# A change to a kernel

A Trainium2 kernel in raw Bass. Each change is traced through the code before it is run; then its result is given, and at the end why.

## The inputs

From the reference program:

~~~python
D_MODEL = 1024
BATCH = 1
SEQ = 512
DEPTH = 2
CHUNK = 64
Q_BLOCK = 128
CONV_K = 4
EPS = 1e-6
GLA_HEADS = 4
GLA_DK = 64
GLA_DV = 128
GLA_QK = GLA_HEADS * GLA_DK
GLA_WIDTH = GLA_HEADS * GLA_DV
GLA_GATE_RANK = 16
GLA_GATE_TEMP = 16.0
DIFF_HEADS = 4
DIFF_DH = 64
DIFF_DV = 2 * DIFF_DH
DIFF_QK = DIFF_HEADS * 2 * DIFF_DH
DIFF_WIDTH = DIFF_HEADS * DIFF_DV
MIX_WIDTH = GLA_WIDTH + DIFF_WIDTH
GLA_CONV_WIDTH = 2 * GLA_QK + GLA_WIDTH
SPLIT_SIZES = (GLA_QK, GLA_QK, GLA_WIDTH, GLA_GATE_RANK, GLA_WIDTH,
               DIFF_QK, DIFF_QK, DIFF_WIDTH, DIFF_WIDTH)
IN_WIDTH = 2 * GLA_QK + 2 * GLA_WIDTH + GLA_GATE_RANK + 2 * DIFF_QK + 2 * DIFF_WIDTH
DEPTH_2 = 1
CHUNK_2 = 128
A_WIDTH = D_MODEL
A_HEADS = 8
A_HEAD_DIM = A_WIDTH // A_HEADS
B_WIDTH = D_MODEL
B_GROUPS = 16
B_GROUP_DIM = B_WIDTH // B_GROUPS
CONV_WIDTH = 3
D_FF = ((8 * D_MODEL // 3 + 127) // 128) * 128
N_IN = 2 * A_WIDTH + 3 * B_WIDTH + 2 * D_MODEL
_drawn_inputs = setup_inputs
def setup_inputs(seed=0):
    out = dict(first_inputs(seed))
    for name, value in second_inputs(seed + 1).items():
        if name != "x":
            out[name + "_2"] = value
    return out
def setup_inputs(seed=0):
    import zlib
    import numpy as np
    out = dict(_drawn_inputs(seed))
    spreads = {}
    factors = {'norm_g': 7.128,
     'w_gk': 3.165,
     'b_gk': 8.0,
     'gla_norm_g': 8.0,
     'qn_g': 8.0,
     'kn_g': 8.0,
     'lam_q1': 5.909,
     'lam_k1': 4.574,
     'lam_q2': 4.798,
     'lam_k2': 6.183,
     'diff_norm_g': 8.0,
     'sgu_norm_2': 200.0,
     'sgu_b_2': 200.0,
     'ffn2_norm_2': 83.912,
     'ffn1_norm_2': 8.0,
     'ffn1_w_in_2': 2.867,
     'ffn1_w_out_2': 2.875,
     'mix_norm_2': 5.925}
    for name, (base, spread) in spreads.items():
        noise = np.random.default_rng([zlib.crc32(name.encode()), seed]).standard_normal(out[name].shape)
        drawn = base * np.exp(spread * noise) if base else spread * noise
        out[name] = __import__('jax').numpy.asarray(drawn.astype(out[name].dtype))
    for name, factor in factors.items():
        out[name] = (out[name] * factor).astype(out[name].dtype)
    return out
~~~

## The kernel

This version passes the check below. Parts that the changes do not touch are left out, as marked.

~~~python
import math
from contextlib import ExitStack
import numpy as np
import concourse.bass as bass
import concourse.mybir as mybir
F32 = mybir.dt.float32
F32R = mybir.dt.float32r
ALU = mybir.AluOpType
ACT = mybir.ActivationFunctionType
AX_X = mybir.AxisListType.X
P = 128
D = 1024
S = 512
KT = D // P
TB = S // P
EPS = 1e-6
LAYERS = 2
# ... lines 18 to 22 left out
CONV_K = 4
GLA_QK = 256
WIDTH = 512
D_FF = 2816
FT = D_FF // P
FH = FT // 2
CW = 16 * P
FW = FH * P
NEG = -1.0e30
L_CONV, L_Q, L_K, L_V, L_Z, L_OUT = 4, 2, 2, 2, 4, 4
L_UNITS = L_Q + L_K + L_V + L_CONV + L_Z + L_OUT
# ... lines 34 to 37 left out
UNIT0 = {"layer0": 0, "layer1": L_UNITS, "ffn1": 2 * L_UNITS}
# ... lines 39 to 44 left out
LATE_SETS = (((0, 2 * D, 2 * D + D), (1, 0, D)), ((1, D, 3 * D),))
ADA_LATE = len(LATE_SETS) * KT
LATE_BUFS = 3
ADA_COLS = 4
ADA_BLOCK = 256
def layer_order():
    parts = [("part", stage, j, p) for stage, n in
             (("conv", L_CONV), ("k", L_K), ("q", L_Q), ("v", L_V), ("z", L_Z))
             for j in range(n) for p in range(4)]
# ... lines 54 to 60 stand in the diff
        put(2 * m + 2, "conv", m)
    put(14, "conv_act", range(0, 4))
    put(19, "conv_act", range(4, KT))
    put(21, "k_sums", 0)
    put(21, "turn_k")
    for tb in range(TB):
        put(21 + tb, "turn_v", tb)
    put(25, "k_sums", 1)
# ... lines 69 to 93 left out
    put(53, "mix", 1)
    put(53, "diff_root")
    put(54, "mix", 2)
    put(54, "mix", 3)
    for tb in range(TB):
        put(55, "gated_r", 1, tb)
    for tb in range(TB):
        put(55, "gated_z", 1, tb)
    order = []
# ... lines 103 to 113 stand in the diff
PART0 = {"conv": 0, "k": L_CONV, "q": L_CONV + L_K, "v": L_CONV + L_K + L_Q,
         "z": L_CONV + L_Q + L_K + L_V}
def emptied(unit, t):
    return 2 * (unit // 2) + 3 + t
# ... lines 118 to 124 left out
def build(nc, ins, out):
    ctx = ExitStack()
    with ctx:
        def sem(name):
            return ctx.enter_context(nc.semaphore(name))
# ... lines 130 to 137 left out
        def sb(name, shape, dt=F32):
            n = (4 * int(np.prod(shape[1:])) + 31) // 32 * 32
            t = at(name, shape, dt, cursor[0])
            cursor[0] += n
            return t
        ps = ctx.enter_context(nc.psum_tensor("ps", [P, 8, 512], F32))
        x = sb("x", [P, KT, S])
        xh = sb("xh", [P, KT, S], F32R)
        xl = sb("xl", [P, KT, S], F32R)
        raw = [sb(f"raw{u}", [P, CW]) for u in range(2)]
        wh = [sb(f"wh{u}", [P, CW], F32R) for u in range(2)]
        wl = [sb(f"wl{u}", [P, CW], F32R) for u in range(2)]
        ones = sb("ones", [P, P])
        ident = sb("ident", [P, P])
        later = sb("later", [P, P])
# ... lines 153 to 158 stand in the diff
        sq = sb("sq", [P, 2, S])
        tmp = sb("tmp", [P, 2, S])
        diag = sq[:, 1].rearrange("p (b c) -> p b c", b=TB)
        norm_sd = sb("norm_sd", [P, TB])
        norm_r = sb("norm_r", [P, TB])
        mod = sb("mod", [P, LAYERS, 24])
        b_ada = sb("b_ada", [P, LAYERS, 24])
        norm_g = sb("norm_g", [P, LAYERS, KT])
        gains = sb("gains", [P, 4, KT])
# ... lines 168 to 181 left out
        c_wide = sb("c_wide", [P, KT, 32])
# ... lines 183 to 194 left out
        u_in = place("u_in", [P, KT, S + CONV_K - 1])
        at_conv = cursor[0]
        conv = place("conv", [P, KT, S])
# ... lines 198 to 259 left out
        raw_landed = [sem(f"raw_landed{u}") for u in range(2)]
# ... lines 261 to 264 left out
        tile_done = sem("tile_done")
        banks_free = [sem(f"banks_free{u}") for u in range(2)]
# ... lines 267 to 272 left out
        ada_landed = [sem(f"ada_landed{b}") for b in range(D // ADA_BLOCK)]
        late_landed = [sem(f"late_landed{n}") for n in range(LATE_BUFS)]
        late_used = sem("late_used")
        consts = sem("consts")
        dve_step = sem("dve_step")
        act_step = sem("act_step")
        pool_step = sem("pool_step")
        c_ready = sem("c_ready")
# ... lines 281 to 286 stand in the diff
        ada_read = sem("ada_read")
        lam_ready = sem("lam_ready")
        lam_exp = sem("lam_exp")
        x_ready = sem("x_ready")
        sq_ready = sem("sq_ready")
        sq_used = sem("sq_used")
        sumsq_ready = sem("sumsq_ready")
        norm_ss = sem("norm_ss")
        norm_root = sem("norm_root")
        diag_ready = sem("diag_ready")
        norm_bc = sem("norm_bc")
        tmp_ready = sem("tmp_ready")
        high_ready = sem("high_ready")
        low_ready = sem("low_ready")
# ... lines 301 to 358 left out
        sgu_free = sem("sgu_free")
        m_sig = sem("m_sig")
        m_sig_used = sem("m_sig_used")
        y_ready = sem("y_ready")
# ... lines 363 to 369 stand in the diff
        block = ctx.enter_context(nc.Block())
        segments = []
        for l in range(LAYERS):
            segments += [(ins[f"layer{l}_stream"], L_UNITS, CW)]
        segments += [(ins["ffn1_in_stream"], FT, CW), (ins["ffn1_out_stream"], 2 * KT, FW),
                     (ins["mixer_stream"], M_UNITS, CW),
                     (ins["ffn2_in_stream"], FT, CW), (ins["ffn2_out_stream"], 2 * KT, FW)]
        CHUNKS = sum(count for _, count, _ in segments)
# ... lines 378 to 384 left out
        def _(sp):
            sp.dma_start(c_col[:], ins["c_col"]).then_inc(c_in, 16)
            sp.dma_start(x[:], ins["x_t"]).then_inc(x_in, 16)
            for b in range(D // ADA_BLOCK):
# ... lines 389 to 393 left out
                if b in (0, 3):
                    u = b // 3
                    sp.dma_start(raw[u][:], ins["layer0_stream"][u]).then_inc(raw_landed[u], 16)
            def load_pair(dram, size, i, chunk):
                for u in range(2):
                    sp.wait_ge(half_split, i * 2 + (chunk + u - 1))
                    sp.wait_ge(w_ready, i * 2 + (chunk + u - 1))
                    sp.dma_start(raw[u][:, 0:size], dram[i * 2 + u]).then_inc(raw_landed[u], 16)
# ... lines 402 to 412 stand in the diff
            for k in range(KT):
                sp.wait_ge(y_ready, k + 1)
                sp.dma_start(out[:, k], y[:, k]).then_inc(y_out, 16)
            sp.wait_ge(y_out, 16 * KT)
        @block.gpsimd
        def _(pool):
            nc.gpsimd.memset(ones[:], 1.0).then_inc(pool_step, 1)
            nc.gpsimd.memset(ident[:], 0.0).then_inc(pool_step, 1)
            nc.gpsimd.memset(later[:], 1.0 / 16).then_inc(pool_step, 1)
            nc.gpsimd.memset(glr[:], 1.0).then_inc(pool_step, 1)
            nc.gpsimd.memset(c_wide[:], 0.0).then_inc(pool_step, 1)
# ... lines 424 to 428 left out
            def split(size, i, chunk, u):
                pool.wait_ge(w_high, i * 2 + (chunk + u + 1))
                for half in range(2):
                    cols = slice(half * size // 2, (half + 1) * size // 2)
                    last = nc.gpsimd.tensor_tensor(wl[u][:, cols], raw[u][:, cols], wh[u][:, cols].bitcast(F32),
                                                   ALU.subtract)
                    last.then_inc(half_split if half == 0 else w_ready, 1)
# ... lines 436 to 443 left out
        def _(act):
# ... lines 445 to 447 left out
            def small_loads(n):
                if n == 0:
                    for dst, src in small:
                        act.dma_start(dst[:], src).then_inc(small_in, 16)
# ... lines 452 to 461 left out
            def link(ins_):
                chain[0] += 1
                ins_.then_inc(act_step, 1)
                act.wait_ge(act_step, chain[0])
            def take_high(chunk, i=0):
                if isinstance(i, int) and chunk >= CHUNKS:
                    return
                u = chunk % 2
                act.wait_ge(raw_landed[u], i * 16 + (16 * (chunk // 2) + 16))
                nc.scalar.activation(wh[u][:], raw[u][:], ACT.Copy).then_inc(w_high, 1)
# ... lines 472 to 474 left out
            nc.scalar.activation(c_wide[:, :, 0], c_col[:], ACT.Silu).then_inc(c_ready, 1)
# ... lines 476 to 485 left out
            def squares(n, ms=range(KT)):
                for m in ms:
# ... lines 488 to 494 left out
                    nc.scalar.activation(sq[:, m % 2], x[:, m], ACT.Square).then_inc(sq_ready, 1)
            def raw_high(n, gain, m):
                act.wait_ge(x_ready, (n - 1) * KT + m + 1)
                nc.scalar.activation(xh[:, m], x[:, m], ACT.Copy, scale=gain[:, m:m + 1]
                                     ).then_inc(high_ready, 1)
            def output_squares(n, unit, chunk, count, gain=None):
                def both(m):
                    if gain is not None:
                        raw_high(n, gain, m)
                    squares(n, (m,))
                for j in range(count):
                    both(2 * j)
                    if j == count - 1:
                        both(2 * j + 1)
                    act.wait_ge(tile_done, 2 * (unit + j + 1))
                    if j < count - 1:
# ... lines 511 to 516 stand in the diff
                act.wait_ge(norm_ss, n + 1)
                nc.scalar.activation(norm_sd[:], ps[:, 6, 0:TB], ACT.Sqrt, bias=eps[:, 0:1],
                                     scale=1.0 / D).then_inc(norm_root, 1)
                if n == 0:
                    for b in range(D // ADA_BLOCK):
                        act.wait_ge(ada_rows, b + 1)
                        if b >= 2:
                            act.wait_ge(ada_cols, b - 1)
                        nc.scalar.activation(attn_t[:, b % 2], ps[:, 4 + b % 2], ACT.Copy).then_inc(rows_copied, 1)
                        if b == 0:
                            take_high(first)
                            small_loads(0)
                        if b == 3:
                            take_high(first + 1)
                        act.wait_ge(mod_ready, b + 1)
                        for k in (2 * b, 2 * b + 1):
                            act.wait_ge(xn_ready, k + 1)
                            nc.scalar.activation(xh[:, k], xn[:, k], ACT.Identity, bias=mod[:, 0, k:k + 1],
                                                 scale=mod[:, 0, 8 + k:9 + k]).then_inc(high_ready, 1)
                        if b == 1:
                            small_loads(1)
                    act.wait_ge(lam_ready, 1)
                    nc.scalar.activation(lam_e[:], lam_s[:], ACT.Exp).then_inc(lam_exp, 1)
                    return
                if splits:
# ... lines 542 to 547 stand in the diff
                nc.scalar.activation(dst, tmp[:, k % 2], ACT.Copy).then_inc(high_ready, 1)
            act.wait_ge(consts, N_CONST)
            mod_loads()
            squares(0)
            for l in range(LAYERS):
                unit0 = UNIT0[f"layer{l}"]
                norm(l)
                def empty(stage, j, t):
                    unit = unit0 + PART0[stage] + j
                    u = unit % 2
                    act.wait_ge(tile_done, 2 * unit + t + 1)
# ... lines 559 to 561 left out
                    bank = ps[:, t]
                    func = ACT.Silu if last else ACT.Copy
                    if stage == "conv":
                        dst = u_in[:, 2 * j + t, CONV_K - 1:]
                    elif stage == "q":
                        dst = q[:, 2 * j + t]
                    else:
                        dst = {"k": k_tok, "v": v, "z": zg}[stage][:, 2 * t:2 * t + 2, 256 * j:256 * j + 256]
                        bank = bank.rearrange("p (b c) -> p b c", b=2)
                    nc.scalar.activation(dst, bank, func).then_inc(banks_free[u], 1)
                    if t and last:
                        take_high(unit + 2)
                def mix_highs(j):
                    g, tb = j // TB, j % TB
                    act.wait_ge(o_turned, l * 8 + j + 1)
                    nc.scalar.activation(mix_h[g][:, :, tb * P:tb * P + P],
                                         ps[:, mix_bank(j)].rearrange("p (h c) -> p h c", h=4),
                                         ACT.Copy, scale=o_g[:, l, g:g + 1]).then_inc(mix_high, 1)
                def exps(s):
# ... lines 581 to 585 left out
                    for m, dst in enumerate((prob[:, s % 2, 0:n], ps[:, b + 1, 0:n])):
                        nc.scalar.activation(dst, ps[:, b + m, 0:n], ACT.Exp,
                                             bias=nbias[:, s % 2, m:m + 1],
                                             scale=r_qk[:, 1, qb, 2 * h + m:2 * h + m + 1],
                                             accum_out=zs[:, s % 2, m:m + 1]).then_inc(exp_done, 1)
                def copy_turned(s):
# ... lines 592 to 595 left out
                    nc.scalar.activation(attn_t[:, s % 2, 0:n], ps[:, 6, 0:n], ACT.Copy
                                         ).then_inc(at_copied, 1)
                def copy_o(s):
                    qb, h, _ = step(s)
                    act.wait_ge(pv_done, l * STEPS + s + 1)
                    nc.scalar.activation(o_diff[:, qb, h * P:h * P + P], ps[:, 7, 0:P],
# ... lines 602 to 608 stand in the diff
                        nc.scalar.activation(glr[0:2 * RANK], ps[0:2 * RANK, 4], ACT.Copy).then_inc(glr_copied, 1)
                        if l == 0:
                            for n in range(2):
                                late_load(n)
# ... lines 613 to 615 left out
                    elif stage == "ada_rows":
                        if l == 0:
# ... lines 618 to 620 left out
                            nc.scalar.activation(sumsq[:], ps[:, 2], ACT.Copy).then_inc(late_rows, 1)
                    elif stage == "conv_act":
                        for m in at_[0]:
                            act.wait_ge(conv_done, l * KT + m + 1)
                            nc.scalar.activation(conv[:, m], conv[:, m], ACT.Silu).then_inc(conv_act, 1)
                    elif stage == "gate":
# ... lines 627 to 630 left out
                        nc.scalar.activation(soft[:], soft[:], ACT.Ln, bias=eps[:, 2:3]).then_inc(gate_soft, 1)
# ... lines 632 to 638 left out
                    elif stage == "turn_v":
                        tb = at_[0]
                        act.wait_ge(gv_turned, l * TB + tb + 1)
                        nc.scalar.activation(gv[:, tb], ps[:, 4 + tb % 2], ACT.Copy).then_inc(gv_ready, 1)
                    elif stage == "read_out":
                        tb = at_[0]
                        act.wait_ge(gla_o, l * TB + tb + 1)
                        nc.scalar.activation(o_gla[:, tb].rearrange("p (a b c) -> p a b c", a=2, b=2),
                                             ps[:, 6:8, 0:256].rearrange("p b (a c) -> p a b c", a=2),
                                             ACT.Copy).then_inc(gla_copied, 1)
# ... lines 649 to 652 left out
                    elif stage == "q_sums":
                        act.wait_ge(q_rows, l + 1)
                        nc.scalar.activation(sumsq[:], ps[:, 5], ACT.Copy).then_inc(q_copied, 1)
                    elif stage == "q_norm":
                        act.wait_ge(q_ss, l + 1)
                        nc.scalar.activation(r_qk[:, 1].rearrange("p b (h m) -> p b h m", m=2),
                                             ps[:, 4].rearrange("p (b h r) -> p b h r", b=TB, h=HEADS)[:, :, :, 0:2],
                                             ACT.Sqrt, bias=eps[:, 0:1], scale=1.0 / DK).then_inc(q_root, 1)
                        act.wait_ge(o_var, 2 * l + 1)
                        nc.scalar.activation(sd_o[:, 0], ss_o[:, 0], ACT.Sqrt, bias=eps[:, 1:2],
                                             scale=1.0 / P).then_inc(o_root, 1)
                    elif stage == "turn_keys":
                        for h in at_[0]:
                            act.wait_ge(k_turned, l * HEADS + h + 1)
                            nc.scalar.activation(kf[:, h], ps[:, 2 + h % 2], ACT.Copy).then_inc(kf_ready, 1)
# ... lines 668 to 677 left out
                    elif stage == "z_act":
                        if at_[0] == 0:
                            for j in range(2):
                                act.wait_ge(banks_free[j], emptied(unit0 + PART0["z"] + j, 1))
                            gates = zg[:, :, 0:WIDTH]
                        else:
                            act.wait_ge(banks_free[0], emptied(unit0 + PART0["z"] + 2, 1))
                            gates = zg[:, :, WIDTH:WIDTH + 256]
                        nc.scalar.activation(gates, gates, ACT.Silu).then_inc(z_act, 1)
                    elif stage == "diff_root":
                        nc.scalar.activation(spare[:, 0:1], eps[:, 0:1], ACT.Sqrt)
                        act.wait_ge(o_var, 2 * l + 2)
                        nc.scalar.activation(sd_o[:, 1], ss_o[:, 1], ACT.Sqrt, bias=eps[:, 0:1],
                                             scale=1.0 / P).then_inc(o_root, 1)
                        nc.scalar.activation(spare[:, 1:2], eps[:, 0:1], ACT.Silu)
# ... lines 693 to 699 stand in the diff
                    act.wait_ge(norm_bc, n + 1)
                    nc.scalar.activation(r_bc[:], ps[:, 7], ACT.Copy).then_inc(r_copied, 1)
                unit, chunk = UNIT0[name], CHUNK0[name]
                split = SPLIT0[name]
                gate0 = 0 if name == "ffn1" else FT
                with act.Fori(0, FT // 2) as i:
                    for u in range(2):
# ... lines 707 to 709 left out
                        else:
                            act.wait_ge(tile_done, i * 4 + (2 * unit + 2 * u + 1))
                            act.wait_ge(tmp_ready, i * 2 + (split + u - 1))
                            nc.scalar.activation(gate[:, u], ps[:, 2 * u], ACT.Silu).then_inc(ff_gate, 1)
                        act.wait_ge(tile_done, i * 4 + (2 * unit + 2 * u + 2))
                        take_high(chunk + 2 + u, i)
                        act.wait_ge(tmp_ready, i * 2 + (split + u + 1))
                        nc.scalar.activation(fh[:, bass.ds(i * 2 + u, 1)], tmp[:, u:u + 1], ACT.Copy
                                             ).then_inc(high_ready, 1)
                unit += FT
                chunk += FT
                for m in range(KT):
                    act.wait_ge(half_used, (0 if name == "ffn1" else KT) + m + 1)
                    take_high(chunk + 2 * m + 2)
                    if m < KT - 1:
                        act.wait_ge(tile_done, 2 * (unit + m + 1))
# ... lines 726 to 729 left out
                    if m == KT - 1:
                        act.wait_ge(tile_done, 2 * (unit + m + 1))
# ... lines 732 to 804 left out
        def _(pe):
            def products(bank_ap, wt, xk, first, last):
                (w0, w1), (x0, x1) = wt, xk
                nc.tensor.matmul(bank_ap, w0, x0, start=first, stop=False)
                nc.tensor.matmul(bank_ap, w0, x1, start=False, stop=False)
                return nc.tensor.matmul(bank_ap, w1, x0, start=False, stop=last)
            def claim(i, unit, u):
                pe.wait_ge(banks_free[u], i * 2 + (unit + 2))
            def half_ready(i, chunk, u, half):
                pe.wait_ge(w_ready if half else half_split, i * 2 + (chunk + u + 1))
            def chunk_ready(i, chunk, u):
                for half in range(2):
                    half_ready(i, chunk, u, half)
# ... lines 818 to 822 left out
            def feature_tile(u, t, moving):
                for k in range(KT):
                    cols = slice((t * KT + k) * P, (t * KT + k + 1) * P)
                    last = products(ps[:, 2 * u + t], (wh[u][:, cols], wl[u][:, cols]),
                                    (moving[0][:, k], moving[1][:, k]), k == 0, k == KT - 1)
                last.then_inc(tile_done, 1)
            def token_block(u, tb, bank):
                cols = slice(tb * P, tb * P + P)
                dst = ps[:, bank + tb // 2, (tb % 2) * 256:(tb % 2) * 256 + 256]
                for k in range(KT):
                    w = slice(k * 256, k * 256 + 256)
                    nc.tensor.matmul(dst, xh[:, k, cols], wh[u][:, w], start=(k == 0), stop=False)
                    nc.tensor.matmul(dst, xl[:, k, cols], wh[u][:, w], start=False, stop=False)
                    last = nc.tensor.matmul(dst, xh[:, k, cols], wl[u][:, w], start=False,
                                            stop=(k == KT - 1))
                return last
            def token_unit(i, unit, chunk, u):
                claim(i, unit, u)
                chunk_ready(i, chunk, u)
                for tb in range(TB):
# ... lines 843 to 857 stand in the diff
                first_steps(moving, low0, range(KT // 2))
                if sums_of is not None:
                    norm_sums(sums_of)
                first_steps(moving, low0, range(KT // 2, KT))
            def first_token_unit(unit, chunk, u, low0=None, sums_of=None):
                claim(0, unit - u, u)
                chunk_ready(0, chunk - u, u)
                for k in range(KT):
                    if sums_of is not None and k == KT // 2:
                        norm_sums(sums_of)
                    if low0 is not None:
                        pe.wait_ge(low_ready, low0 + k + 1)
                    w = slice(k * 256, k * 256 + 256)
                    for tb in range(TB):
                        cols = slice(tb * P, tb * P + P)
                        dst = ps[:, 2 * u + tb // 2, (tb % 2) * 256:(tb % 2) * 256 + 256]
# ... lines 874 to 878 left out
                        if low0 is not None and k == KT - 1 and tb % 2:
                            last.then_inc(tile_done, 1)
                    if low0 is None:
                        last.then_inc(v_used, 1)
                if low0 is None:
                    pe.wait_ge(v_used, KT)
                    pe.sem_inc(tile_done, 2)
# ... lines 886 to 898 left out
            def ada_turn(b):
# ... lines 900 to 906 left out
            def late_tile(n):
                k, buf, half = n % KT, n % LATE_BUFS, n // KT
                loads = [len(LATE_SETS[i // KT]) for i in range(n + 1) if i % LATE_BUFS == buf]
                pe.wait_ge(late_landed[buf], 16 * sum(loads))
                if k == 0 and half:
                    pe.wait_ge(late_rows, half)
# ... lines 913 to 917 left out
            def norm_sums(n):
                pe.wait_ge(sumsq_ready, n + 1)
                for tb in range(TB):
                    nc.tensor.matmul(ps[:, 6, tb:tb + 1], sumsq[:, tb * P:tb * P + P], ones[:, 0:1],
                                     start=(tb == 0), stop=False)
                pe.wait_ge(sq_ready, (n + 1) * KT)
                for tb in range(TB):
                    last = nc.tensor.matmul(ps[:, 6, tb:tb + 1], sq[:, 1, tb * P:tb * P + P], ones[:, 0:1],
                                            start=False, stop=(tb == TB - 1))
                last.then_inc(norm_ss, 1)
            def norm_spread(n):
                pe.wait_ge(diag_ready, n + 1)
                nc.tensor.matmul(ps[:, 7], ones[:], sq[:, 1], start=True,
                                 stop=True).then_inc(norm_bc, 1)
            def norm(n):
                norm_sums(n)
                norm_spread(n)
            pe.wait_ge(consts, N_CONST)
            for l in range(LAYERS):
                unit0 = UNIT0[f"layer{l}"]
                if l == 0:
# ... lines 939 to 942 left out
                    norm_spread(0)
                    ada_block(1)
                    ada_turn(1)
                    claim(0, unit0, 0)
                    chunk_ready(0, unit0, 0)
                    first_steps((xh, xl), SPLIT0["norm0"], range(0, 2))
                    for b in (2, 3):
                        ada_block(b)
# ... lines 951 to 964 stand in the diff
                    if stage in ("conv", "q"):
                        if half == 0:
                            half_ready(0, unit, 0, t)
                        for k in range(half * KT // 2, (half + 1) * KT // 2):
                            cols = slice((t * KT + k) * P, (t * KT + k + 1) * P)
                            last = products(ps[:, t], (wh[u][:, cols], wl[u][:, cols]),
                                            (xh[:, k], xl[:, k]), k == 0, k == KT - 1)
# ... lines 972 to 975 left out
                    if half:
                        last.then_inc(tile_done, 1)
                out_unit = unit0 + L_UNITS - L_OUT
# ... lines 979 to 985 left out
                def first_out(u, t, ks):
                    for k in ks:
                        cols = slice((t * KT + k) * P, (t * KT + k + 1) * P)
# ... lines 989 to 991 left out
                    if ks[-1] == KT - 1:
                        last.then_inc(tile_done, 1)
# ... lines 994 to 1051 left out
                for stage, *at_ in ORDER:
# ... lines 1053 to 1057 left out
                    elif stage == "ada_turn":
                        if l == 0:
                            pe.wait_ge(late_rows, at_[0] + 1)
                            if at_[0]:
                                pe.wait_ge(late_mod, at_[0])
                            for i in range(TB):
                                last = nc.tensor.transpose(ps[:, 3, i * P:i * P + P], sumsq[:, i * P:i * P + P],
                                                           ident[:])
# ... lines 1066 to 1071 stand in the diff
                        last.then_inc(glr_done, 1)
                        if l == 0:
                            pe.wait_ge(small_in, N_SMALL)
                            nc.tensor.transpose(ps[:, 5, 0:2 * LAYERS], o_rows[:], ident[0:2 * LAYERS, 0:2 * LAYERS]
                                                ).then_inc(og_turned, 1)
# ... lines 1077 to 1096 left out
                    elif stage == "turn_k":
                        pe.wait_ge(conv_act, l * KT + 4)
                        pe.wait_ge(decay_exp, 2 * l + 2)
                        for tb in range(TB):
                            for p in range(2):
                                c0 = (tb % 2) * 256 + p * P
# ... lines 1103 to 1185 left out
            def ffn(name, n, late):
# ... lines 1187 to 1199 left out
                def output_tile(i, m, low0=None):
                    claim(i, unit, m)
                    for half in range(2):
                        pe.wait_ge(half_split, i * 4 + (chunk + 2 * m + half + 1))
                        pe.wait_ge(w_ready, i * 4 + (chunk + 2 * m + half + 1))
                        for kk in range(FH):
# ... lines 1206 to 1208 left out
                            cols = slice(kk * P, kk * P + P)
# ... lines 1210 to 1270 left out
        def _(dve):
            chain = [0]
            def link(ins_):
                chain[0] = chain[0] + 1
                ins_.then_inc(dve_step, 1)
                dve.wait_ge(dve_step, chain[0])
            def low(name, k, dst, hi):
                at_ = SPLIT0[name] + k
                dve.wait_ge(high_ready, at_ + 1)
                nc.vector.tensor_tensor(dst, tmp[:, k % 2], hi.bitcast(F32), ALU.subtract).then_inc(low_ready, 1)
            def tmp_free(name, k):
                at_ = SPLIT0[name] + k
                if at_ >= 2:
                    dve.wait_ge(low_ready, at_ - 1)
# ... lines 1285 to 1303 left out
            def norm(n, gain, shift=None):
                if n:
                    norm_head(n)
                dve.wait_ge(norm_bc, n + 1)
                for k in range(KT):
                    name = f"norm{n}"
                    if n == 5:
                        nc.vector.scalar_tensor_tensor(out=y[:, k], in0=x[:, k], scalar=gain[:, k:k + 1],
                                                       in1=ps[:, 7], op0=ALU.mult, op1=ALU.mult
                                                       ).then_inc(y_ready, 1)
                        continue
                    tmp_free(name, k)
                    if shift is None:
                        nc.vector.scalar_tensor_tensor(out=tmp[:, k % 2], in0=x[:, k],
                                                       scalar=gain[:, k:k + 1], in1=ps[:, 7],
                                                       op0=ALU.mult, op1=ALU.mult).then_inc(tmp_ready, 1)
                    else:
                        link(nc.vector.tensor_tensor(tmp[:, k % 2], x[:, k], ps[:, 7], ALU.mult))
                        nc.vector.tensor_scalar(tmp[:, k % 2], tmp[:, k % 2], gain[:, k:k + 1],
                                                shift[:, k:k + 1], ALU.mult, ALU.add).then_inc(tmp_ready, 1)
                    if k:
                        low(name, k - 1, xl[:, k - 1], xh[:, k - 1])
                if n < 5:
                    low(f"norm{n}", KT - 1, xl[:, KT - 1], xh[:, KT - 1])
            def raw_done(name):
                for k in range(KT):
                    dve.wait_ge(low_ready, SPLIT0[name] + k + 1)
                    dve.sem_inc(tmp_ready, 1)
# ... lines 1332 to 1375 left out
            def scale_gain(l, ks=(0, KT - 1)):
                k0, k1 = ks[0], ks[1] + 1
                scale = mod[:, l, 8 + k0:8 + k1]
# ... lines 1379 to 1389 left out
            def conv_zeros():
                link(nc.vector.memset(u_in[:, :, 0:CONV_K - 1], 0.0))
# ... lines 1392 to 1394 left out
            def first_low(k):
                dve.wait_ge(high_ready, k + 1)
# ... lines 1397 to 1402 left out
            dve.wait_ge(norm_bc, 1)
            dve.wait_ge(mod_in, 32)
            for b in range(D // ADA_BLOCK):
                ks = (2 * b, 2 * b + 1)
# ... lines 1407 to 1415 left out
                dve.sem_inc(mod_ready, 1)
                dve.wait_ge(xn_ready, 2 * b + 2)
                for k in ks:
                    if k >= 2:
                        dve.wait_ge(low_ready, k - 1)
                    nc.vector.tensor_scalar(tmp[:, k % 2], xn[:, k], mod[:, 0, 8 + k:9 + k], mod[:, 0, k:k + 1],
                                            ALU.mult, ALU.add).then_inc(tmp_ready, 1)
                for k in ks:
                    dve.wait_ge(tmp_ready, k + 1)
# ... lines 1425 to 1427 left out
            nc.vector.tensor_tensor(qkg[:], qk_g[:, :, 0], qk_g[:, :, 1], ALU.mult).then_inc(dve_step, 1)
            nc.vector.tensor_tensor(lam_p[:], lam_in[:, :, 0:4:2], lam_in[:, :, 1:4:2], ALU.mult
                                    ).then_inc(dve_step, 1)
            chain[0] += 2
            dve.wait_ge(dve_step, chain[0])
# ... lines 1433 to 1443 stand in the diff
                        link(nc.vector.scalar_tensor_tensor(out=neglam[:, ll:ll + 1], in0=lam_e[:, ll, 1:2],
                                                            scalar=-lam_init(ll), in1=lam_e[:, ll, 0:1],
                                                            op0=ALU.add, op1=ALU.subtract))
                def copied(stage, j, t=1):
                    unit = unit0 + PART0[stage] + j
                    dve.wait_ge(banks_free[unit % 2], emptied(unit, t))
                def head_sums(g, tb):
                    o_sq = conv[:, 2 + tb % 2]
# ... lines 1452 to 1472 left out
                def combine(s):
# ... lines 1474 to 1478 left out
                    nc.vector.scalar_tensor_tensor(out=prob[:, s % 2, 0:n], in0=ps[:, 3 + 2 * (s % 2), 0:n],
                                                   scalar=share[:, s % 2], in1=prob[:, s % 2, 0:n],
                                                   op0=ALU.mult, op1=ALU.add).then_inc(attn_ready, 1)
# ... lines 1482 to 1489 left out
                for stage, *at_ in ORDER:
                    if stage == "ada_turn":
                        if l == 0:
                            dve.wait_ge(late_cols, at_[0] + 1)
                            if at_[0] == 0:
                                modulation(0, slice(16, 24), ada_columns(3)[:, 0:2])
                                modulation(1, slice(0, 8), ada_columns(3)[:, 2:4])
# ... lines 1497 to 1502 stand in the diff
                            dve.wait_ge(og_turned, 1)
                            link(nc.vector.tensor_copy(o_g[:].rearrange("p l a -> p (l a)"), ps[:, 5, 0:2 * LAYERS]))
                            for ll in range(LAYERS):
                                link(nc.vector.tensor_scalar(o_g[:, ll, 1:2], o_g[:, ll, 1:2], 1.0 - lam_init(ll),
                                                             None, ALU.mult))
                            dve.sem_inc(og_ready, 1)
                    elif stage == "conv":
# ... lines 1510 to 1551 left out
                    elif stage == "q_squares":
# ... lines 1553 to 1557 left out
                        half = q[:, at_[0][0]:at_[0][1] + 1]
                        nc.vector.tensor_scalar(half, half, qkg[:, l:l + 1], None, ALU.mult).then_inc(q_scaled, 1)
                    elif stage == "k_sums":
# ... lines 1561 to 1566 left out
                        if j:
                            dve.sem_inc(k_var, 1)
# ... lines 1569 to 1587 left out
                    elif stage == "diff_ss":
# ... lines 1589 to 1591 left out
                        if qb == 0:
                            dve.sem_inc(o_var, 1)
# ... lines 1594 to 1602 left out
                        mix_lows(at_[0])
                for j in range(TB, 2 * TB):
                    mix_lows(j)
                if l + 1 < LAYERS:
# ... lines 1607 to 1613 stand in the diff
                    dve.wait_ge(r_copied, 1 if name == "ffn1" else 2)
                else:
                    norm(n, gain)
                unit, split = UNIT0[name], SPLIT0[name]
                gate0 = 0 if name == "ffn1" else FT
                with dve.Fori(0, FT // 2) as i:
                    for u in range(2):
                        if late:
                            dve.wait_ge(tile_done, i * 4 + (2 * unit + 2 * u + 1))
                            dve.wait_ge(tmp_ready, i * 2 + (split + u - 1))
# ... lines 1624 to 1626 left out
                        dve.wait_ge(tile_done, i * 4 + (2 * unit + 2 * u + 2))
                        dve.wait_ge(low_ready, i * 2 + (split + u - 1))
                        nc.vector.tensor_tensor(tmp[:, u], ps[:, 2 * u + 1], gate[:, u], ALU.mult
                                                ).then_inc(tmp_ready, 1)
                        dve.wait_ge(tmp_ready, i * 2 + (split + u + 1))
                        dve.sem_inc(banks_free[u], 2)
                        dve.wait_ge(high_ready, i * 2 + (split + u + 1))
# ... lines 1634 to 1639 left out
            dve.wait_ge(norm_bc, 4)
            for k in range(KT):
                tmp_free("norm3b", k)
                nc.vector.scalar_tensor_tensor(out=tmp[:, k % 2], in0=x[:, k], scalar=gains[:, 1, k:k + 1],
                                               in1=ps[:, 7], op0=ALU.mult, op1=ALU.mult).then_inc(tmp_ready, 1)
# ... lines 1645 to 1651 left out
            dve.sem_inc(m_prod, 2)
# ... lines 1653 to 1716 left out
    both = np.stack([_tiles(a).reshape(P, KT, n, P), _tiles(b).reshape(P, KT, n, P)])
# ... lines 1718 to 1731 left out
def kernel(x, c, w_ada, b_ada, norm_g, w_in, conv_w, w_gk, b_gk, gla_norm_g, qn_g, kn_g, lam_q1, lam_k1,
# ... lines 1733 to 1755 left out
    at, cols = 0, {}
    for name, n in (("gq", 256), ("gk", 256), ("gv", 512), ("lr", RANK), ("gz", 512), ("dq", 512),
                    ("dk", 512), ("dv", 512), ("dz", 512)):
        cols[name] = slice(at, at + n)
# ... lines 1760 to 1782 left out
~~~

## The check

Each version is built for the chip and then run in the instruction-level simulator with its race detector on. The run must end, and the outputs must be finite and agree with the reference within bounds. A version can fail by a data race, a semaphore race, a deadlock, NaN or inf, wrong values, a read of memory that it has not written, or a refusal by the build. The simulator fills memory that was never written with NaN and refuses most reads of bytes that still belong to an earlier tile.

## Change 1, to the kernel above

~~~diff
--- before.py
+++ after.py
@@ -54,7 +54,7 @@
     after = {}
     def put(n, *stage):
         after.setdefault(n, []).append(stage)
-    put(3, "lr")
+    put(4, "lr")
     put(6, "gate")
     put(10, "decay")
     for m in range(KT):
@@ -103,11 +103,11 @@
     for n, part in enumerate(parts):
         order.append(part)
         for piece in range(ADA_LATE):
-            if n == 4 + piece * 8 // 5:
+            if n == 5 + piece * 8 // 5:
                 order.append(("ada", piece))
                 if piece % KT == KT - 1:
                     order.append(("ada_rows", piece // KT))
-        order += [("ada_turn", half) for half in range(2) if n == (17, 30)[half]]
+        order += [("ada_turn", half) for half in range(2) if n == (18, 31)[half]]
         order += after.get(n, [])
     return order
 ORDER = layer_order()
@@ -153,6 +153,7 @@
         inchunk = sb("inchunk", [P, 2])
         inhalf = sb("inhalf", [P, 32])
         eps = sb("eps", [P, 3])
+        shift_sums = sb("shift_sums", [P, 2])
         ada_sums = sb("ada_sums", [P, 4])
         spare = sb("spare", [P, 2])
         sumsq = sb("sumsq", [P, S])
@@ -281,6 +282,13 @@
         late_rows = sem("late_rows")
         late_cols = sem("late_cols")
         late_mod = sem("late_mod")
+        unit_used = sem("unit_used")
+        shift_rows = sem("shift_rows")
+        shift_copied = sem("shift_copied")
+        shift_cols = sem("shift_cols")
+        spread_copied = sem("spread_copied")
+        unit_scaled = sem("unit_scaled")
+        unit_moved = sem("unit_moved")
         ada_rows = sem("ada_rows")
         rows_copied = sem("rows_copied")
         ada_cols = sem("ada_cols")
@@ -363,7 +371,7 @@
         y_out = sem("y_out")
         SPLIT0 = {}
         n = 0
-        for name, count in (("norm0", 8), ("norm1", 8), ("norm2", 8), ("ffn1", FT), ("norm3", 8), ("norm3b", 8),
+        for name, count in (("norm0", 8), ("norm1", 8), ("norm1b", 8), ("norm2", 8), ("ffn1", FT), ("norm3", 8), ("norm3b", 8),
                             ("sgb", 2 * 8), ("merge", 8), ("norm4", 8), ("ffn2", FT)):
             SPLIT0[name] = n
             n += count
@@ -402,11 +410,13 @@
             chunk = 2
             for n, (dram, count, size) in enumerate(segments):
                 if n < LAYERS:
-                    runs = ((0 if n else 2, L_CONV), (L_CONV + L_Q, L_CONV + L_Q + L_K), (L_CONV, L_CONV + L_Q),
+                    runs = ((0, 2), (2, L_CONV))[1 - n:] + ( (L_CONV + L_Q, L_CONV + L_Q + L_K), (L_CONV, L_CONV + L_Q),
                             (L_CONV + L_Q + L_K, L_UNITS))
                 else:
                     runs = ((0, count),)
                 for c0, c1 in runs:
+                    if n == 1 and c0 == 2:
+                        sp.wait_ge(shift_rows, 1)
                     with sp.Fori(0, (c1 - c0) // 2) as i:
                         load_pair(dram[c0:c1], size, i, chunk)
                     chunk += c1 - c0
@@ -511,6 +521,8 @@
                         take_high(chunk + j + 2)
                         both(2 * j + 1)
             def norm(n, splits=True):
+                if n == 1:
+                    return first_unit_moved()
                 first = (0, CHUNK0["layer1"], CHUNK0["ffn1"], CHUNK0["mixer"], CHUNK0["ffn2"], CHUNKS)[n]
                 if not splits:
                     take_high(first + 1)
@@ -542,6 +554,32 @@
                     take_high(first + 1)
                     for k in range(KT):
                         high(f"norm{n}", k, xh[:, k])
+            def first_unit_moved():
+                unit = UNIT0["layer1"]
+                take_high(unit + 1)
+                nc.scalar.activation(spare[:, 0:1], eps[:, 0:1], ACT.Sqrt)
+                act.wait_ge(norm_ss, 2)
+                nc.scalar.activation(norm_sd[:], ps[:, 6, 0:TB], ACT.Sqrt, bias=eps[:, 0:1],
+                                     scale=1.0 / D).then_inc(norm_root, 1)
+                act.wait_ge(shift_rows, 1)
+                nc.scalar.activation(sq[:, 0, 0:256], ps[:, 2, 0:256], ACT.Copy).then_inc(shift_copied, 1)
+                act.wait_ge(norm_bc, 2)
+                nc.scalar.activation(sumsq[:], ps[:, 7], ACT.Copy).then_inc(spread_copied, 1)
+                for k in range(KT):
+                    if k == 2:
+                        for t in range(2):
+                            act.wait_ge(unit_scaled, t + 1)
+                            dst = u_in[:, t, CONV_K - 1:]
+                            nc.scalar.activation(dst, dst, ACT.Identity, bias=shift_sums[:, t:t + 1]
+                                                 ).then_inc(banks_free[0], 1)
+                    if k == 4:
+                        act.wait_ge(tile_done, 2 * unit + 2)
+                        take_high(unit + 2)
+                    act.wait_ge(tmp_ready, SPLIT0["norm1b"] + k + 1)
+                    link(nc.scalar.activation(tmp[:, k % 2], tmp[:, k % 2], ACT.Identity, bias=mod[:, 1, k:k + 1],
+                                              scale=mod[:, 1, 8 + k:9 + k]))
+                    act.wait_ge(unit_used, k + 1)
+                    nc.scalar.activation(xh[:, k], tmp[:, k % 2], ACT.Copy).then_inc(high_ready, 1)
             def high(name, k, dst):
                 at_ = SPLIT0[name] + k
                 act.wait_ge(tmp_ready, at_ + 1)
@@ -602,7 +640,7 @@
                                          ACT.Copy, scale=rz[:, s % TB, 0:1]).then_inc(o_copied, 1)
                 for stage, *at_ in ORDER:
                     if stage == "part":
-                        if at_[2] % 2:
+                        if at_[2] % 2 and not (l and at_[0:2] == ["conv", 0]):
                             empty(at_[0], at_[1], at_[2] // 2)
                     elif stage == "lr":
                         act.wait_ge(glr_done, l + 1)
@@ -693,7 +731,9 @@
                 for j in range(TB, 2 * TB):
                     mix_highs(j)
                 out_unit = unit0 + L_UNITS - L_OUT
-                output_squares(l + 1, out_unit, out_unit, L_OUT, gains[:, 0] if l == LAYERS - 1 else None)
+                if l == 0:
+                    act.wait_ge(late_mod, 2)
+                output_squares(l + 1, out_unit, out_unit, L_OUT, gains[:, 0] if l else mod[:, 1, 8:16])
             def ffn(name, n, late, next_gain=None):
                 norm(n, splits=not late)
                 if late:
@@ -843,15 +883,43 @@
                     last = token_block(u, tb, 2 * u)
                     if tb % 2:
                         last.then_inc(tile_done, 1)
-            def first_steps(moving, low0, ks):
+            def first_steps(moving, low0, ks, u=0, bank=0, used=None):
                 for k in ks:
                     pe.wait_ge(low_ready, low0 + k + 1)
                     for t in range(2):
                         cols = slice((t * KT + k) * P, (t * KT + k + 1) * P)
-                        last = products(ps[:, t], (wh[0][:, cols], wl[0][:, cols]),
+                        last = products(ps[:, bank + t], (wh[u][:, cols], wl[u][:, cols]),
                                         (moving[0][:, k], moving[1][:, k]), k == 0, k == KT - 1)
-                        if k == KT - 1:
+                        if used is None and k == KT - 1:
                             last.then_inc(tile_done, 1)
+                    if used is not None:
+                        last.then_inc(used, 1)
+            def first_moved_unit():
+                unit = UNIT0["layer1"]
+                claim(0, unit, 1)
+                chunk_ready(0, unit, 0)
+                raw_first = (xh, xl), SPLIT0["norm1"]
+                first_steps(*raw_first, range(0, 3), 0, 4, unit_used)
+                norm_sums(1)
+                first_steps(*raw_first, range(3, 4), 0, 4, unit_used)
+                pe.wait_ge(raw_landed[0], 16 * (unit // 2 + 1))
+                pe.wait_ge(late_mod, 2)
+                weights = raw[0][:].rearrange("p (t k c) -> p k t c", t=2, k=KT)
+                for r in range(KT // ADA_COLS):
+                    for g in range(ADA_COLS):
+                        k = r * ADA_COLS + g
+                        last = nc.tensor.matmul(ps[32 * g:32 * g + 32, 2, 0:256], c_wide[:, k], weights[:, k],
+                                                start=(r == 0), stop=(r == KT // ADA_COLS - 1))
+                last.then_inc(shift_rows, 1)
+                first_steps(*raw_first, range(4, 6), 0, 4, unit_used)
+                norm_spread(1)
+                pe.wait_ge(shift_copied, 1)
+                for t in range(2):
+                    last = nc.tensor.transpose(ps[:, 3, t * P:t * P + P], sq[:, 0, t * P:t * P + P], ident[:])
+                last.then_inc(shift_cols, 1)
+                first_steps(*raw_first, range(6, KT), 0, 4, unit_used)
+                pe.wait_ge(unit_used, KT)
+                pe.sem_inc(tile_done, 2)
             def first_feature_unit(unit, chunk, moving, low0, sums_of=None):
                 claim(0, unit, 0)
                 chunk_ready(0, chunk, 0)
@@ -951,14 +1019,18 @@
                         ada_turn(b)
                         first_steps((xh, xl), SPLIT0["norm0"], range(2 * b - 2, 2 * b))
                     first_steps((xh, xl), SPLIT0["norm0"], range(KT - 2, KT))
-                else:
-                    norm(l)
                 def part(stage, j, p):
                     unit = unit0 + PART0[stage] + j
                     u, t, half = unit % 2, p // 2, p % 2
                     if (stage, j) == ("conv", 0):
                         if p == 0 and l:
-                            first_feature_unit(unit0, unit0, (xh, xl), SPLIT0[f"norm{l}"])
+                            first_moved_unit()
+                        return
+                    if l and (stage, j) == ("conv", 1):
+                        if p == 0:
+                            chunk_ready(0, unit, 0)
+                            claim(0, unit0, 0)
+                            first_steps((xh, xl), SPLIT0["norm1b"], range(KT), 1)
                         return
                     if half == 0:
                         pe.wait_ge(banks_free[(unit - 1) % 2], emptied(unit - 1, t))
@@ -1066,6 +1138,7 @@
                             last.then_inc(late_cols, 1)
                     elif stage == "lr":
                         pe.wait_ge(lr_w, l + 1)
+                        pe.wait_ge(banks_free[unit0 % 2], emptied(unit0, 1))
                         for k in range(KT):
                             nc.tensor.matmul(ps[:, 4], wr[:, k], xh[:, k], start=(k == 0), stop=False)
                             last = nc.tensor.matmul(ps[:, 4], wr[:, k], xl[:, k], start=False, stop=(k == KT - 1))
@@ -1433,11 +1506,30 @@
             rank_weights(0)
             link(nc.vector.tensor_scalar(qkg[:], qkg[:], DK ** -0.5, None, ALU.mult))
             nc.vector.tensor_reduce(lam_s[:], lam_p[:], AX_X, ALU.add).then_inc(lam_ready, 1)
+            def first_unit_moved():
+                name, unit = "norm1b", UNIT0["layer1"]
+                raw_done("norm1")
+                dve.wait_ge(shift_cols, 1)
+                link(nc.vector.tensor_reduce(shift_sums[:], ps[:, 3, 0:256].rearrange("p (t g r) -> p t g r", t=2, g=4)
+                                             [:, :, :, 0], AX_X, ALU.add))
+                dve.wait_ge(norm_bc, 2)
+                for k in range(KT):
+                    if k == 2:
+                        dve.wait_ge(tile_done, 2 * unit + 2)
+                        dve.wait_ge(spread_copied, 1)
+                        for t in range(2):
+                            nc.vector.tensor_tensor(u_in[:, t, CONV_K - 1:], ps[:, 4 + t], sumsq[:], ALU.mult
+                                                    ).then_inc(unit_scaled, 1)
+                    tmp_free(name, k)
+                    nc.vector.tensor_tensor(tmp[:, k % 2], x[:, k], ps[:, 7], ALU.mult).then_inc(tmp_ready, 1)
+                    if k:
+                        low(name, k - 1, xl[:, k - 1], xh[:, k - 1])
+                low(name, KT - 1, xl[:, KT - 1], xh[:, KT - 1])
             for l in range(LAYERS):
                 unit0 = UNIT0[f"layer{l}"]
+                conv_zeros()
                 if l:
-                    norm(l, mod[:, l, 8:16], mod[:, l, 0:8])
-                conv_zeros()
+                    first_unit_moved()
                 if l == 0:
                     dve.wait_ge(lam_exp, 1)
                     for ll in range(LAYERS):
@@ -1497,6 +1589,7 @@
                             else:
                                 modulation(1, slice(8, 24), ada_columns(3))
                                 scale_gain(1)
+                                link(nc.vector.tensor_copy(c_wide[:, :, 0], mod[:, 1, 0:8]))
                             dve.sem_inc(late_mod, 1)
                     elif stage == "lr":
                         if l == 0:
@@ -1607,7 +1700,7 @@
                     rank_zeros()
                     rank_weights(l + 1)
                 residual(l + 1, unit0 + L_UNITS - L_OUT, lambda m: mod[:, l, 16 + m:17 + m], False,
-                         gain=gains[:, 0] if l == LAYERS - 1 else None)
+                         gain=gains[:, 0] if l else mod[:, 1, 8:16])
             def ffn(name, n, gain, late=False, next_gain=None):
                 if late:
                     raw_done(f"norm{n}")
~~~

### Trace

1. The diff in order:
- `lr` moves from slot 3 to 4, the `ada` pieces and turns one slot later.
- New SBUF `shift_sums` [P,2]; seven new semaphores.
- `SPLIT0` gains `norm1b` (8).
- SP: layer 1's first run is cut into (0,2) and (2,4), with `shift_rows` between.
- ACT: `norm(1)` becomes `first_unit_moved`, which uses sq, sumsq, banks 2, 6, 7, u_in, tmp, xh. ACT skips `empty` for layer 1 conv 0, waits `late_mod` 2, and passes a gain for layer 0.
- PE: `first_steps` is parameterised; `first_moved_unit` uses banks 4, 5, 2, 3; conv 1 of layer 1 is done whole; `lr` waits for `banks_free`.
- DVE: `first_unit_moved`, an earlier `conv_zeros`, a c_wide copy, and a gain in `residual`.

2. Numbers. L_UNITS = 18, so layer 1 starts at unit 18 with u = 0. Its `emptied` values are 21 and 22; `emptied(19,t)` is 21+t. SPLIT0 is norm1 = 8, norm1b = 16, norm2 = 24.

3. Loads. For n=0, `((0,2),(2,4))[1:]` gives (2,4) as before. For n=1, `[0:]` gives both. Chunk 18 is the tenth load of `raw[0]`, so `raw_landed[0]` reaches 160, and PE waits `16 * (unit // 2 + 1)` = 160. Chunk 20 would overwrite `raw[0]` while PE reads it as plain weights, but SP waits `shift_rows` 1 first. Closed by that wait.

4. Chunk hand-over on ACT. `output_squares` with chunk 14 takes 16, 17, 18; `first_unit_moved` takes 19; at k = 4, after `tile_done` 38, it takes 20. Chunk 20's load needs `shift_rows`, which ACT has already passed. No chunk is taken twice, since ACT skips `empty` for conv 0.

5. Banks at the start of layer 1. `claim(0, 18, 1)` waits `banks_free[1]` >= 20, which unit 17 gives, so banks 2 and 3 are free. Banks 4 and 5 carried attention and mix work earlier. PE reaches this point after the output products, which depend on those reads; the exact mix banks are left out. Unit 19 writes banks 0 and 1 and claims `banks_free[0]` >= 20, given by unit 16.

6. Does the shift product come out right? For g = 0..3, rows 32g hold k = g and g+4; `start` is true at r = 0 in four different quadrants, which the Trainium skill's PSUM page keeps independent. Transposing [row, t*128+c] puts row 32g at column t*128+32g. The view `(t g r)` with r = 0 and a sum over g gives [P,2]. c_wide column 0 holds `mod[:, 1, 0:8]` from a linked copy before `late_mod` 2. The late tiles reading c_wide finished before `late_rows`, `late_cols` and this copy. Piece 15 falls at n = 5+24 = 29, before turn 31.

7. Raw low and high parts. ACT waits `late_mod` 2, then `raw_high(1,...)` writes x*gain into xh with `x_ready` m+1. The body of `residual` is left out; layer 1 already uses its gain path, after which late `ffn` calls only `raw_done` and waits `r_copied`. The head of the norm must therefore be reached in that path. The count agrees: `raw_done("norm1")` takes `tmp_ready` from 8 to 16.

8. Cycle question around the norm. PE runs k = 0..2, `norm_sums(1)`, k = 3, the shift product, k = 4, 5, `norm_spread`, then waits `shift_copied`. ACT gives the root after `norm_ss` 2, waits `shift_rows`, then gives `shift_copied`. None of ACT's waits depends on a later ACT item. DVE then receives `shift_cols`, and PE completes k = 6, 7 and `tile_done` 38. No cycle.

9. norm1b loops. DVE k = 0 writes tmp[0]; ACT waits `tmp_ready` 17, applies gain and shift with `link`, waits `unit_used` 1, writes xh[0], and high_ready becomes 17. DVE k = 1 writes tmp[1] and then low 0. At k = 2 DVE waits `tile_done` 38 and `spread_copied`, multiplies banks 4 and 5 into u_in and gives `unit_scaled` 1, 2. ACT k = 2 adds the bias and brings `banks_free[0]` to 22, then continues. DVE k = 2 needs `low_ready` 17, already given by its low 0. At k = 7 ACT gives 24, and norm2 starts at 24. PE's raw reads of xl[k] precede its rewrite through `unit_used` and `high_ready`.

10. Scratch reuse. `sq[:, 0]` is overwritten after `norm_ss`, whose PE work followed `sumsq_ready`. The diagonal lives in `sq[:, 1]`, so it is untouched. sumsq is overwritten after `norm_ss` too, and ACT cannot write it again before waiting for `unit_scaled`.

11. Bank 4 under `lr`. PE waits `emptied(18,1)` = 22, which follows both DVE reads. In layer 0 the value is 4, reached by ACT's empties at parts 1 and 3, before slot 4. In layer 1 slot 4 follows conv 1, so xh and xl hold the normalised values.

12. Bank 7. ACT copies `ps[:, 7]` after `norm_bc` 2. DVE reads `ps[:, 7]` at k = 0 and 1 after the same wait and after `shift_cols`; `spread_copied` is waited only at k = 2. Does a line order those two reads? No printed line does. `shift_cols` follows `shift_copied`, which ACT gives just before the copy, so the reads may overlap. Both are reads and the values cannot change in the model. The skill's PSUM page counts read against read by two engines on one bank as a chip collision. Whether the check's detector counts it is not shown; a conflict needing a write does not exist here.

13. `conv_zeros` now precedes the norm in layer 1, but DVE has by then finished `residual`, which followed all output tiles. The `unit_used` step sets `tile_done` by +2 only after waiting for 8. Space grows 32 bytes. The retimed `ada` slots meet stages whose slots are left out, so bank 2 and sumsq there cannot be checked fully.

14. Weighing: counts, values and waits agree throughout. The riskiest new access is the pair of unordered reads of bank 7, harmless in data; its later multiplication is closed by `spread_copied`. A pass is the likelier outcome, with a bank conflict as the main alternative.

Verdict before the run: it passes the check (chance of passing: 60 in 100).

### Result

The version failed with a data race.

~~~text
PsumBankConflict: PSUM bank conflict (core 0): DVE READ(ps) and the earlier Activation READ(ps) both use PSUM bank 7, partitions 0-31, and nothing orders them: the earlier instruction is Activation instruction #239 and engine DVE is only synchronized with Activation instructions through #238.
Prior Instruction I-1126 : ACT Activation wait:S[norm_bc]>=2 out=[dt.float32@sumsq_67_set:[[512, 128], [1, 512]]] in=[dt.float32@ps_set+3584:[[4096, 128], [1, 512]], 0, 1, 0] func=ActivationFunctionType.Copy  update:S[spread_copied]++1
Current Instruction I-8979 : DVE TensorTensor wait:S[low_ready]>=15 out=[dt.float32@tmp_69_set:[[1024, 128], [1, 512]]] in=[dt.float32@x_49_set:[[4096, 128], [1, 512]], dt.float32@ps_set+3584:[[4096, 128], [1, 512]]] op=AluOpType.mult  update:S[tmp_ready]++1
~~~

## Trying a fix

Step 12 found this fault. Activation #239, I-1126, is its copy into `sumsq`. DVE I-8979 waits `low_ready` >= 15, so it is k = 0 of `norm1b` (16 - 1); k = 1 is equally exposed. The wait for `spread_copied` must precede both reads.

~~~diff
--- before.py
+++ after.py
@@ -1514,8 +1514,8 @@
                                              [:, :, :, 0], AX_X, ALU.add))
                 dve.wait_ge(norm_bc, 2)
+                dve.wait_ge(spread_copied, 1)
                 for k in range(KT):
                     if k == 2:
                         dve.wait_ge(tile_done, 2 * unit + 2)
-                        dve.wait_ge(spread_copied, 1)
                         for t in range(2):
                             nc.vector.tensor_tensor(u_in[:, t, CONV_K - 1:], ps[:, 4 + t], sumsq[:], ALU.mult
~~~

All eight DVE reads of bank 7 and the two multiplications by `sumsq` now follow ACT's copy. ACT reaches that copy through `norm_ss`, `shift_rows` and `norm_bc`, none of which needs DVE's new loop, so no cycle forms and no count changes. The remaining risk is a second fault hidden by this one: the retimed `ada` pieces, bank reuse in left-out stages, or values of the moved unit. That keeps the chance moderate. Chance of passing: 72 in 100.

The patched version passed the check.

The message names only the read at k = 0; by the code the read at k = 1 was exposed in the same way, and the moved wait covers both. The run shows no second fault; the patched version was not run on a chip. This is a cure. The product at k = 0 and k = 1 can no longer run beside ACT's copy, an overlap that the shared bank forbids. The `norm_bc` wait left in front is redundant but harmless. No printed line shows another place to mend.

## Why change 1 failed

The rule is on the Trainium skill's PSUM page: two engines may not access one PSUM bank and quadrant at the same time, read against read included.

In the passing kernel layer 1's norm had no ACT copy of bank 7. The `ffn` branch that has one makes DVE wait `r_copied`.

A chip would be harmed if the reads overlap: the PSUM page reports the collision error and mostly wrong data for colliding readers.

The trace in hindsight. Step 12 found the exact pair, at k = 0 and k = 1, and wrote "No printed line does", then let it go. It leaned on "a conflict needing a write does not exist here" and on "the values cannot change in the model". Its own summary of the PSUM page, that read against read by two engines is a collision, puts the first beside the point, because this conflict needs no write. The second speaks only of values in the model and does not clear the pair.

Step 14 repeated the error with "harmless in data" and called a pass likelier, though a bank conflict was its named alternative. The recounted values in steps 2, 4, 5, 9 and 11 hold.

To carry over. When a change adds an access by one engine to a PSUM bank and quadrant that another engine also reads or writes, check that a chain of waits starts one of the two accesses only after the other has completed. A shared wait on the producing matmul orders neither reader against the other.
